# A change to a kernel

A Trainium2 kernel in Tile. Each change is traced through the code before it is run; then its result is given, and at the end why.

## The inputs

From the reference program:

~~~python
D_MODEL = 1024
BATCH = 1
SEQ = 256
DEPTH = 1
NORM_EPS = 1e-6
D_FF = 2816
ATTN_HEAD_DIM = 64
ATTN_HEADS_PER_GROUP = 4
ATTN_GROUPS = ((128, 1), (512, 4), (2048, 16))
N_ATTN_GROUPS = 3
ATTN_WIDTH = N_ATTN_GROUPS * ATTN_HEADS_PER_GROUP * ATTN_HEAD_DIM
ATTN_OUT_WIDTH = ATTN_HEADS_PER_GROUP * ATTN_HEAD_DIM
ROPE_THETA = 500000.0
ROPE_DIM = ATTN_HEAD_DIM // 4
RWKV_HEAD_DIM = 64
RWKV_WIDTH = D_MODEL
RWKV_HEADS = RWKV_WIDTH // RWKV_HEAD_DIM
DECAY_LORA = 64
ICLR_LORA = 64
GATE_LORA = 160
RWKV_GN_EPS = 64e-5
RWKV_STREAM = 3 * RWKV_WIDTH + DECAY_LORA + ICLR_LORA + GATE_LORA
IN_COLS = 3 * ATTN_WIDTH + RWKV_STREAM + 2 * D_MODEL
DEPTH_2 = 2
N_A_LAYERS = DEPTH_2 // 2
N_B_LAYERS = DEPTH_2 - N_A_LAYERS
RET_HEADS = 4
RET_QK_DIM = D_MODEL // RET_HEADS
RET_V_DIM = 2 * RET_QK_DIM
RET_CHUNK = 128
RET_ROT_BASE = 10000.0
ATT_HEADS = 8
ATT_HEAD_DIM = D_MODEL // ATT_HEADS
ROPE_DIM_2 = ATT_HEAD_DIM // 4
MOBA_BLOCK = 256
MOBA_TOPK = 3
MOBA_Q_CHUNK = 32
def setup_inputs(seed=0):
    out = dict(first_inputs(seed))
    for name, value in second_inputs(seed + 1).items():
        if name != "x":
            out[name + "_2"] = value
    return out
def setup_inputs(seed=0):
    import zlib
    import numpy as np
    out = dict(_drawn_inputs(seed))
    spreads = {}
    factors = {'gate_bias': 2.723,
     'rwkv_w2': 8.0,
     'kv_norm_2': 8.0,
     'attn_norm_2': 8.0,
     'router_group_b_2': 6.315,
     'router_expert_b_2': 6.409}
    for name, (base, spread) in spreads.items():
        noise = np.random.default_rng([zlib.crc32(name.encode()), seed]).standard_normal(out[name].shape)
        drawn = base * np.exp(spread * noise) if base else spread * noise
        out[name] = jnp.asarray(drawn.astype(out[name].dtype))
    for name, factor in factors.items():
        out[name] = (out[name] * factor).astype(out[name].dtype)
    return out
~~~

## The kernel

This version passes the check below. Parts that the changes do not touch are left out, as marked.

~~~python
from collections import deque
from contextlib import ExitStack
import concourse.bass as bass
import concourse.tile as tile
from concourse import mybir
from concourse.masks import make_identity
F32 = mybir.dt.float32
F32R = mybir.dt.float32r
AF = mybir.ActivationFunctionType
ALU = mybir.AluOpType
AX = mybir.AxisListType.X
PSUM = bass.MemoryType.PSUM
P = 128
S = 256
D = 1024
KD = D // P
# ... lines 17 to 20 left out
def weave(*gens):
    gens = list(gens)
    clock, ready, cond = 0.0, [0.0] * len(gens), [None] * len(gens)
    alive = set(range(len(gens)))
    while alive:
        free = []
        for i in sorted(alive):
            if cond[i] is not None and cond[i]():
                cond[i], ready[i] = None, clock
            if cond[i] is None:
                free.append(i)
        now = [i for i in free if ready[i] <= clock]
        if not now:
            clock = min(ready[i] for i in free)
            continue
        i = now[0]
        try:
            r = next(gens[i])
        except StopIteration:
            alive.discard(i)
            continue
        if callable(r):
            cond[i] = r
        else:
            clock += r[0]
            ready[i] = clock + r[1]
# ... lines 47 to 55 left out
class Stream:
    def __init__(self, net, blocks):
        self.net, self.blocks = net, blocks
        self.parts = []
        for i, (kind, src) in enumerate(blocks):
            _, k, cols = src.shape
# ... lines 62 to 65 left out
    def slots(self, es, name, n, **kw):
        pool = es.enter_context(
            self.net.tc.tile_pool(name=name, bufs=n, reuse_waits="tile", **kw)
# ... lines 69 to 74 left out
    def halves(self, es, name, n, **kw):
        self.hp = es.enter_context(
            self.net.tc.tile_pool(name=name, bufs=n, reuse_waits="tile", **kw)
# ... lines 78 to 95 left out
    def splits(self, upto):
        while self.split < min(upto, len(self.parts)):
# ... lines 98 to 109 left out
            _, k, cols = t.shape
# ... lines 111 to 126 left out
    def take(self, n=1):
        p = self.taken
        for q in range(p - 8, p):
            self.done.pop(q, None)
            if q >= 0 and self.blocks[self.parts[q][0]][0] == "m" and self.parts[q][0] in self.raw:
                self.tokens.append(self.raw.pop(self.parts[q][0])[1])
        self.ready()
        out = []
        for q in range(p, p + n):
            i = self.parts[q][0]
            if self.blocks[i][0] == "m":
                out.append(self.block(self.raw[i][0], i))
                self.split = max(self.split, q + 1)
            else:
                out.append(self.done[q])
        self.taken += n
        return out[0] if n == 1 else out
class Net:
    def __init__(self, ctx, tc, a):
        self.tc, self.nc, self.a, self.ctx = tc, tc.nc, a, ctx
        nc = self.nc
        self.const = ctx.enter_context(tc.tile_pool(name="const", bufs=1))
        self.small = ctx.enter_context(tc.tile_pool(name="small", bufs=4))
        self.res = ctx.enter_context(tc.tile_pool(name="res", bufs=1))
        self.xp = None
        self.ident = self.const.tile([P, P], F32, name="ident")
# ... lines 153 to 155 left out
    def pool(self, es, name, bufs=1, **kw):
        return es.enter_context(
            self.tc.tile_pool(name=name, bufs=bufs, reuse_waits="tile", **kw)
        )
    def banks(self, es, **kw):
        for name, n in kw.items():
            pool = self.pool(es, "b" + name, n, space=PSUM)
            setattr(
                self, name,
                lambda pool=pool, name=name: pool.tile([P, 512], F32, tag=name, name=name),
            )
# ... lines 167 to 170 left out
        self.before, self.ones = mk([P, P], "before"), mk([P, P], "ones")
# ... lines 172 to 188 left out
    def open_x(self):
        self.xp = self.tc.tile_pool(name="xp", bufs=1, side="right", reuse_waits="tile")
# ... lines 191 to 207 left out
    def wst(self, out, u, nk, c0, xh, xl, k0=0, start=True, stop=True):
        for k in range(nk):
            self.mm3(
                out, u.hi(k, c0, c0 + P), u.lo(k, c0, c0 + P), xh[:, k0 + k, :], xl[:, k0 + k, :],
                start and k == 0, stop and k == nk - 1,
            )
            if k % 4 == 3 or k == nk - 1:
                yield 0.33 * (k % 4 + 1), 0.0
    def wmv(self, out, u, nk, c0, c1, xh, xl, b, k0=0, start=True, stop=True):
# ... lines 217 to 233 left out
    def wide(self, ps, us, xh, xl):
        for b in range(2):
            for i, u in enumerate(us):
                yield from self.wmv(
                    ps[:, b * 256:(b + 1) * 256], u, 4, 0, 256, xh, xl, b, k0=4 * i,
                    start=i == 0, stop=i == 1,
                )
    def squares(self, scr, x, b):
        nc = self.nc
        s = [self.small.tile([P, 1], F32, tag=f"ss{h}", name=f"ss{h}") for h in range(2)]
        for h in range(2):
            c = slice(h * 512, h * 512 + 512)
            nc.scalar.activation(scr[:, b, c], x[:, b, c], AF.Square, accum_out=s[h])
            if h == 0:
                nc.vector.tensor_scalar(s[0], s[0], 1.0 / D, EPS, op0=ALU.mult, op1=ALU.add)
        nc.vector.tensor_scalar(s[1], s[1], 1.0 / D, s[0], op0=ALU.mult, op1=ALU.add)
        return s[1]
    def tsplit(self, src, n, b, hi, lo, bank):
        for c in range(0, n, 4):
            m = min(4, n - c)
            ps = bank()
            for j in range(m):
                self.nc.tensor.transpose(
                    ps[:, j * P:(j + 1) * P], src[:, b, (c + j) * P:(c + j + 1) * P], self.ident
# ... lines 258 to 262 left out
    def halves_of_x(self):
        return [
            self.res.tile([P, KD, S], F32R, tag=f"x{i}", name=f"x{i}") for i in "hl"
        ]
    def add(self, x, accs, b, scale=1.0):
        for h in range(2):
            xs = x[:, b, h * 512:(h + 1) * 512]
            self.nc.vector.scalar_tensor_tensor(
                xs, accs[2 * b + h], scale, xs, op0=ALU.mult, op1=ALU.add
            )
    def down(self, accs, u, nk, xh, xl, k0, first, last):
        for b in range(2):
            for h in range(2):
                yield from self.wmv(
                    accs[2 * b + h], u, nk, h * 512, h * 512 + 512, xh, xl, b, k0=k0,
                    start=first, stop=last,
                )
    def rope(self, pool, ps, cos, sin, out, perm):
        nc = self.nc
        r = pool.tile([P, 512], F32, tag="rr", name="rr")
        v = lambda t: t.rearrange("p (c t) -> p c t", c=2)
        nc.scalar.activation(out, v(ps), AF.Copy)
        nc.vector.stream_shuffle(v(r), out, perm)
        bc = lambda t: t.unsqueeze(1).to_broadcast([P, 2, S])
        nc.vector.tensor_tensor(out, out, bc(cos), op=ALU.mult)
        nc.vector.tensor_tensor(v(r), v(r), bc(sin), op=ALU.mult)
        nc.vector.tensor_tensor(out, out, v(r), op=ALU.add)
    def softmax(self, pool, sc, scale):
        nc = self.nc
        mx = self.small.tile([P, 1], F32, tag="mx", name="mx")
        nc.vector.tensor_reduce(mx, sc, axis=AX, op=ALU.max)
        nc.vector.tensor_scalar(mx, mx, -scale, None, op0=ALU.mult)
        sm = self.small.tile([P, 1], F32, tag="sm", name="sm")
        nc.scalar.activation(sc, sc, AF.Exp, bias=mx, scale=scale, accum_out=sm)
        rl = self.small.tile([P, 1], F32, tag="rl", name="rl")
        nc.vector.reciprocal(rl, sm)
        return rl
def kcols(w, c0, c1):
    return w[:, c0:c1].rearrange("(k p) c -> p k c", p=P)
def krows(w, r0, r1, c0=0, c1=D):
    return w[r0:r1, c0:c1].rearrange("(k p) c -> p k c", p=P)
def ffn_units(a, n):
    wg, wu, wd = (a[f"ffn{n}_w_{x}"][0] for x in ("gate", "up", "down"))
    out = []
    for f in range(0, F, 256):
        out += [("c", kcols(wg, f, f + 256)), ("c", kcols(wu, f, f + 256))]
# ... lines 309 to 311 left out
class Ffn:
    def __init__(self, net, ws, xh, xl):
        self.net, nc = net, net.nc
        es = self.es = ExitStack()
        pool = net.pool(es, "ffn", 2)
        net.banks(es, ps=4, acc=4)
        self.accs, self.scale, self.bank = [net.acc() for _ in range(4)], 0.5, net.ps
        accs = self.accs
        def up():
# ... lines 321 to 323 left out
            for _ in range(2):
                ps = net.ps()
                for j in range(2):
                    yield from net.wst(ps[:, j * S:(j + 1) * S], ws.take(), KD, 0, xh, xl)
# ... lines 328 to 333 left out
        def down(f0, h):
            for k in range(2):
                yield from net.down(
                    accs, ws.take(), 1, *h, k, f0 == 0 and k == 0, f0 + 256 == F and k == 1
                )
        prev = None
        for f0 in range(0, F, 256):
            run(up())
            if prev is not None:
                run(down(*prev))
            prev = f0, self.h
        run(down(*prev))
# ... lines 346 to 359 stand in the diff
    out += [("r", krows(a["w_o"][0], k, k + 256)) for k in range(0, D, 256)]
    return out
def two_of(w, c):
    return "c", kcols(w, c, c + 2 * P)
class Mixer:
    def __init__(self, net, ws, xh, xl, xd, gd):
        self.n, self.ws, self.xh, self.xl, self.gd = net, ws, xh, xl, gd
        self.scale = 1.0
# ... lines 368 to 393 stand in the diff
                self.pre = net.pool(ps, "prep", 2)
# ... lines 395 to 408 stand in the diff
        gates = gp.tile([P, 16, S], F32, name="gates")
        for i in range(0, 16, 4):
            nc.scalar.dma_start(gates[:, i:i + 4], self.gd[:, i:i + 4])
        net.gains(net.ctx, side="right")
        x = self.x = net.open_x()
        nc.scalar.dma_start(x, xd)
        yh, yl = (gp.tile([P, KD, S], F32R, name=f"y{i}") for i in "hl")
        dah, dal = (gp.tile([P, 2, S], F32R, name=f"da{i}") for i in "hl")
        net.halve(dah, dal, self.da)
        run(self.merge(gates, dah, dal, yh, yl))
        self.accs, self.bank = [net.acc() for _ in range(4)], net.ps
        for k in range(KD):
            run(net.down(self.accs, ws.take(), 1, self.xh, self.xl, k, k == 0, k == KD - 1))
        self.es = es
# ... lines 423 to 428 stand in the diff
        for c in range(0, KD, 2):
            net.halve(yh[:, c:c + 2], yl[:, c:c + 2], self.y[:, c:c + 2])
        for c in range(0, 16, 4):
            nc.scalar.activation(gates[:, c:c + 4], gates[:, c:c + 4], AF.Sigmoid)
        us = ws.take(2)
        for c in range(0, KD, 2):
            ps = net.ps()
            for j in range(2):
                for k, u in enumerate(us):
                    yield from net.wst(
                        ps[:, j * S:(j + 1) * S], u, 1, (c + j) * P, dah, dal, k0=k, start=k == 0, stop=k == 1
                    )
            gt = gates[:, c:c + 2, :]
            nc.vector.tensor_tensor(gt, gt, v(ps), op=ALU.mult)
        for c in range(0, KD, 2):
            ps = net.ps()
            for j in range(2):
                yield from net.wst(ps[:, j * S:(j + 1) * S], ws.take(), KD, 0, yh, yl)
            m, g1 = gates[:, KD + c:KD + c + 2, :], gates[:, c:c + 2, :]
            nc.vector.tensor_tensor(m, m, v(ps), op=ALU.mult)
            nc.vector.tensor_tensor(g1, g1, m, op=ALU.add)
# ... lines 450 to 456 stand in the diff
            ("rwkv_mu", 26), ("rwkv_k_k", 8), ("rwkv_k_a", 8), ("rwkv_a0", 8), ("rwkv_r_k", 8),
            ("rwkv_ln_w", 8), ("rwkv_ln_b", 8), ("gate_bias", 16),
        ]
        for name, n in items:
            v = a[name][0]
            if len(v.shape) == 2:
                v = v.rearrange("h d -> (h d)")
            self.pcol[name] = r
            nc.gpsimd.dma_start(nat[r:r + n, :], v[0:n * P].rearrange("(j p) -> j p", p=P))
            r += n
# ... lines 467 to 473 stand in the diff
        self.omka = self.keep.tile([P, 8], F32, name="omka")
        nc.vector.tensor_scalar(
            self.omka, self.pt[:, self.pcol["rwkv_k_a"]:self.pcol["rwkv_k_a"] + 8], -1.0, 1.0,
            op0=ALU.mult, op1=ALU.add,
        )
    def par(self, name, j, n=P):
        c = self.pcol[name] + j
        return self.pt[:n, c:c + 1]
    def shift(self, ps, m, mus, outs):
        nc = self.n.nc
        pz = self.pz[self.npz % 2]
# ... lines 485 to 491 stand in the diff
            nc.vector.scalar_tensor_tensor(
                outs[i], d[:n, i, :], mus[i], pv[:n, i, :], op0=ALU.mult, op1=ALU.add
# ... lines 494 to 503 stand in the diff
            yield from net.wst(ps[:, j * S:(j + 1) * S], ws.take(), KD, 0, self.xh, self.xl)
        self.shift(ps, 2, [self.par("rwkv_mu", 24), self.par("rwkv_mu", 25)], [self.zz, self.sg])
        ps = net.ps()
        yield from net.wst(ps[:, 0:S], ws.take(), KD, 0, self.xh, self.xl)
        self.shift(ps, 1, [self.par("mu_tail", 0, 32)], [self.sg2])
        nc.scalar.activation(self.tw[0:64, :], self.zz[0:64, :], AF.Tanh)
        nc.scalar.activation(self.sg, self.sg, AF.Sigmoid)
        nc.scalar.activation(self.sg2, self.sg2, AF.Sigmoid)
    def gate_cols(self):
        net, nc = self.n, self.n.nc
        for i in range(0, 16, 2):
            ps = net.ps()
            for j in range(2):
                yield from net.wst(
                    ps[:, j * S:(j + 1) * S], self.ws.take(), KD, 0, self.xh, self.xl
                )
            t = self.gts.tile([P, 2, S], F32, tag="gt", name="gt")
            for j in range(2):
                nc.scalar.activation(
                    t[:, j, :], ps[:, j * S:(j + 1) * S], AF.Identity,
                    bias=self.par("gate_bias", i + j),
                )
            nc.gpsimd.dma_start(self.gd[:, i:i + 2, :], t)
    def attn_setup(self, pool):
        nc, a = self.n.nc, self.n.a
        one = lambda shape, name: pool.tile(shape, F32, name=name)
        self.cos, self.sin = one([P, S], "cos"), one([P, S], "sin")
        msk = one([P, 3, S], "msk")
        self.msk = [msk[:, :, P:], msk]
        for t, name in (
            (self.cos, "c_cos1"), (self.sin, "c_sin1"), (msk, "c_dil")
        ):
# ... lines 536 to 542 stand in the diff
            ps = net.ps()
            yield from net.wide(ps, ws.take(2), self.xh, self.xl)
            nc.scalar.activation(
                self.v[:, :, g * 256:(g + 1) * 256], ps.rearrange("p (b c) -> p b c", b=2), AF.Copy
# ... lines 547 to 553 stand in the diff
                for j in range(2):
# ... lines 555 to 566 stand in the diff
                sc = pool.tile([P, 3, nk], F32, tag=f"sc{b}", name="sc")
                for g0, gn in ((0, 3),) if b == 0 else ((0, 2), (2, 1)):
                    ps = net.at()
                    pv = ps[:, :gn * nk].rearrange("p (g k) -> p g k", g=gn)
                    for g in range(gn):
                        nc.tensor.matmul(
                            pv[:, g, :], qk[r0:r0 + 64, g0 + g, 0, b * P:(b + 1) * P],
                            qk[r0:r0 + 64, g0 + g, 1, 0:nk], start=True, stop=True,
                        )
                    nc.vector.tensor_tensor(
                        sc[:, g0:g0 + gn], pv, self.msk[b][:, g0:g0 + gn], op=ALU.add
                    )
                rl = net.softmax(pool, sc.rearrange("p g k -> p (g k)"), 0.125)
                yield 0.65 * (b + 1), 2.5 + 2.0 * b
                pt = pool.tile([P, 3, b + 1, P], F32, tag=f"pt{b}", name="pt")
                flat = pt.rearrange("p g k t -> p (g k) t")
                n = 3 * (b + 1)
                for i0 in range(0, n, 4):
                    m = min(4, n - i0)
                    ps = net.at()
                    for i in range(m):
                        g, kb = divmod(i0 + i, b + 1)
                        nc.tensor.transpose(
                            ps[:, i * P:(i + 1) * P], sc[:, g, kb * P:(kb + 1) * P], net.ident
                        )
                    nc.scalar.activation(
                        flat[:, i0:i0 + m, :],
                        ps[:, :m * P].rearrange("p (i t) -> p i t", i=m), AF.Copy,
                    )
                yield 0.11 * n, 1.0
                ps = net.at()
                for i in range(n):
                    g, kb = divmod(i, b + 1)
                    col = (4 * g + h) * 64
                    nc.tensor.matmul(
                        ps[:, 0:64], flat[:, i, :], self.v[:, kb, col:col + 64],
                        start=i == 0, stop=i == n - 1,
                    )
                nc.vector.tensor_scalar(
# ... lines 606 to 613 stand in the diff
                nc.tensor.transpose(
                    ps[:, c * S + b * P:c * S + b * P + P], self.dan[:, b, c * P:(c + 1) * P], net.ident
                )
        nc.scalar.activation(self.da, ps.rearrange("p (c t) -> p c t", c=2), AF.Copy)
# ... lines 618 to 624 stand in the diff
        one = lambda shape, name: self.pool.tile(shape, F32, name=name)
        self.w2, self.a2 = pre([65, D], "w2"), pre([P, D], "a2")
        nc.gpsimd.dma_start(self.w2[0:64], a["rwkv_w2"][0])
        nc.gpsimd.dma_start(self.w2[64:65], a["rwkv_w0"][0:1])
        nc.gpsimd.dma_start(self.a2[64:P], a["rwkv_a2"][0])
        self.ld = self.dram.tile([64, 64, 64], F32, name="ld")
        self.xd = self.dram.tile([P, 32, 96], F32, name="xd")
        self.gc = one([P, 8, 4], "gc")
        self.uv = [one([P, 2, 2, 512], f"uv{i}") for i in range(2)]
    def streams(self, q):
        net = self.n
        out = []
        if q > 1:
            yield lambda: ("prep", q - 2) in self.flags
        for nm in "krv":
            ch = "rkv".index(nm) * 8 + 2 * q
            z = self.zp.tile([P, 2, S], F32, tag=f"z{nm}", name=f"z{nm}")
            ps = net.ps()
            for j in range(2):
                yield from net.wst(ps[:, j * S:(j + 1) * S], self.ws.take(), KD, 0, self.xh, self.xl)
            self.shift(
                ps, 2, [self.par("rwkv_mu", ch), self.par("rwkv_mu", ch + 1)], [z[:, 0], z[:, 1]]
            )
            out.append(z)
        self.z[q] = out
    def prep(self, q):
        net, nc, a, pre = self.n, self.n.nc, self.n.a, self.pre
        E = 0.6065306597126334
        tt = nc.vector.tensor_tensor
        mk = lambda shape, tag, bufs=None: pre.tile(shape, F32, tag=tag, name=tag, bufs=bufs)
        kept = lambda shape, tag: self.pool.tile(shape, F32, tag=tag, name=tag, bufs=8)
# ... lines 656 to 661 left out
        ps = net.rw()
        for b in range(2):
            nc.tensor.matmul(
                ps[:, b * 256:(b + 1) * 256], self.tw[:, b * P:(b + 1) * P], w2, start=True, stop=True
            )
        pa = net.rw()
        for i in range(2):
            nc.tensor.matmul(
                pa[:, i * S:(i + 1) * S], a2[64:P, i * P:(i + 1) * P], self.zz[64:P, :],
# ... lines 671 to 674 left out
        for i in range(2):
            nc.scalar.activation(
                av[:, i], pa[:, i * S:(i + 1) * S], AF.Sigmoid, bias=self.par("rwkv_a0", 2 * q + i)
            )
        sqs = []
        for i in range(2):
            sq = mk([P, S], "kk")
            nc.scalar.activation(sq, zk[:, i, :], AF.Square, scale=self.par("rwkv_k_k", 2 * q + i))
            sqs.append(sq)
        yield 1.7, 2.0
        ss = net.rw()
# ... lines 686 to 695 left out
        for i in range(2):
            cum = net.rw()
# ... lines 698 to 709 left out
        ps = net.rw()
        for b in range(2):
            nc.tensor.transpose(ps[0:4, b * P:(b + 1) * P], rs[:, b * 4:b * 4 + 4], net.ident)
# ... lines 713 to 715 left out
        bc = net.rw()
# ... lines 717 to 719 left out
        for i in range(2):
            J = 2 * q + i
# ... lines 722 to 724 left out
            nc.vector.scalar_tensor_tensor(
                kk, zk[:, i, :], self.par("rwkv_k_k", J), bc[:, i * S:(i + 1) * S],
# ... lines 727 to 729 left out
            nc.vector.tensor_scalar(
                k2, av[:, i], self.par("rwkv_k_a", J), self.omka[:, J:J + 1], op0=ALU.mult, op1=ALU.add
# ... lines 732 to 734 left out
            ra = self.ra[J] = kept([P, 4, 2, 64], "ra")
            nc.vector.scalar_tensor_tensor(
                ra[:, :, 1, :], nv(kk), -1.0, nv(fl(GE)), op0=ALU.mult, op1=ALU.mult
# ... lines 738 to 744 left out
            tt(ra[:, :, 0, :], nv(zr[:, i, :]), nv(fl(G)), op=ALU.mult)
            nc.vector.scalar_tensor_tensor(
                k2, zr[:, i, :], self.par("rwkv_r_k", J), k2, op0=ALU.mult, op1=ALU.mult
# ... lines 748 to 750 left out
        for i in range(2):
            J = 2 * q + i
            bk, k2 = bks[i]
            mt = self.mt[J] = kept([P, 8, P], "mt")
            for h in range(2):
                ps = net.rw()
                for n in range(4):
                    nc.tensor.matmul(
                        ps[:, n * P:(n + 1) * P],
                        bk[64 * h:64 * h + 64, n].rearrange("p x c -> p (x c)"),
                        self.ra[J][64 * h:64 * h + 64, n].rearrange("p x c -> p (x c)"),
                        start=True, stop=True,
                    )
                tt(
                    mt[:, h * 4:h * 4 + 4, :], ps.rearrange("p (n c) -> p n c", n=4),
# ... lines 766 to 768 left out
            for e in range(2):
                pb = 64 if e == 0 else 0
                src = mt.rearrange("p (h b e) c -> p e h b c", h=2, e=2)
# ... lines 772 to 777 left out
            bkn = self.bkn[J] = kept([P, 4, P], "bkn")
            ps = net.rw()
            for n in range(4):
                nc.tensor.transpose(
                    ps[:, n * P:(n + 1) * P], bk[:, n].rearrange("p x c -> p (x c)"), net.ident
                )
            nc.scalar.activation(bkn, ps.rearrange("p (n c) -> p n c", n=4), AF.Copy)
            ps = net.rw()
# ... lines 786 to 788 left out
            nc.scalar.activation(bon, bon, AF.Identity, bias=self.par("rwkv_ln_b", J))
            yield 0.9, 0.0
        ps = net.rw()
        for b in range(2):
            for i in range(2):
                nc.tensor.transpose(
                    ps[:, (2 * b + i) * P:(2 * b + i + 1) * P], zv[:, i, b * P:(b + 1) * P], net.ident
                )
        pv = ps.rearrange("p (b c) -> p b c", b=2)
        o = 256 * (q % 2)
        for e in range(2):
            r = slice(64 * e, 64 * e + 64)
            nc.scalar.activation(self.uv[q // 2][r, :, e, o:o + 256], pv[r], AF.Copy)
# ... lines 802 to 811 stand in the diff
            mk = lambda shape, tag: pool.tile(shape, F32, tag=tag, name=tag)
            blk = mk([P, 32, 32], "blk")
            X = mk([P, 32, 32], "X")
            eye = a["c_eye32"]
            nc.gpsimd.dma_start(
                X.rearrange("p s t -> p (s t)"), bass.AP(eye.tensor, eye.offset, [[0, P], [1, 1024]])
            )
            for i in range(2):
# ... lines 820 to 822 left out
            for s in range(31):
# ... lines 824 to 829 left out
                tt(X[:, 0:r, s + 1:], X[:, 0:r, s + 1:], tv, op=ALU.add)
# ... lines 831 to 837 left out
            ):
                for e in range(2):
                    o = 64 * (1 - e)
                    nc.gpsimd.dma_start(
                        xd[o + r.start:o + r.stop, :, c].rearrange("s i t -> i s t"),
                        src[e * 32:e * 32 + 32],
                    )
            nc.gpsimd.dma_start(wt, xd)
# ... lines 846 to 849 left out
            for g in range(0, 32, 16):
                for e in range(2):
                    pb = 64 if e == 0 else 0
                    zp = net.rw()
                    for i in range(16):
                        J, h, b = items[g + i]
                        nc.tensor.matmul(
                            zp[pb + 32:pb + 64, i * 32:i * 32 + 32],
                            mt[J][pb:pb + 32, h * 4 + 2 * b + e, 96:P], wt[pb:pb + 32, g + i, 64:96],
                            start=True, stop=True,
                        )
                    nc.vector.tensor_copy(fl(zt[pb + 32:pb + 64, g:g + 16]), zp[pb + 32:pb + 64, :])
                yield 2.5, 0.9
            for g in range(0, 32, 16):
                for e in range(2):
                    pb = 64 if e == 0 else 0
                    wp = net.rw()
                    for i in range(16):
                        nc.tensor.matmul(
                            wp[pb:pb + 32, i * 32:i * 32 + 32], zt[pb + 32:pb + 64, g + i, :],
                            wt[pb + 32:pb + 64, g + i, 32:64], start=True, stop=True,
                        )
                    nc.scalar.activation(
                        wt[pb:pb + 32, g:g + 16, 32:64],
# ... lines 874 to 883 stand in the diff
        uv, wt, gc = self.uv[half], self.wt[:, 16 * half:16 * half + 16], self.gc[:, 4 * half:4 * half + 4]
        mk = lambda shape, tag, bufs=None: pool.tile(shape, F32, tag=tag, name=tag, bufs=bufs)
        heads = [(j, h, (2 * j + h) * 64) for j in range(4) for h in range(2)]
        c = slice(half * 512, half * 512 + 512)
        g2a, g2b = mk([P, 512], "g2a"), mk([32, 512], "g2b")
        nc.gpsimd.dma_start(g2a, a["rwkv_g2"][0][0:P, c])
        nc.gpsimd.dma_start(g2b, a["rwkv_g2"][0][P:160, c])
        sts = [mk([P, 4, 2, 64], f"st{half}{i}", 1) for i in range(2)]
# ... lines 892 to 894 left out
        st = yt = None
        def add_state(o, j, n, i):
            if st is not None:
                nc.tensor.matmul(
                    o[:, j * P:(j + 1) * P], ra[j][:, n, i, :],
                    st[:, j].rearrange("p h v -> p (h v)"), start=True, stop=False,
                )
        for n in range(4):
            b, e = divmod(n, 2)
            pk, pb = (0, 64) if e == 0 else (64, 0)
            ps = net.rw()
            for j, h, c in heads:
                if h == 0:
                    add_state(ps[pb:pb + 64, :], j, n, 1)
                nc.tensor.matmul(
                    ps[pb:pb + 64, c:c + 64], mt[j][pk:pk + 64, h * 4 + n, 64:P],
# ... lines 911 to 915 left out
            ps = net.rw()
            for j, h, c in heads:
                nc.tensor.matmul(
                    ps[pb:pb + 64, c:c + 64], wt[pb:pb + 64, j * 4 + h * 2 + b, 0:64],
# ... lines 920 to 923 left out
            if n < 3:
                ps = net.rw()
                for j, h, c in heads:
                    nc.tensor.matmul(
                        ps[64 * h:64 * h + 64, j * 64:j * 64 + 64], bkn[j][:, n, 64 * h:64 * h + 64],
# ... lines 929 to 931 left out
                pv = ps[:, 0:S].rearrange("p (j v) -> p j v", j=4)
                for h in range(2):
                    r = slice(64 * h, 64 * h + 64)
                    gb = gc[r, :, n].unsqueeze(2).to_broadcast([64, 4, 64])
                    if st is None:
                        tt(new[r, :, h, :], pv[r], gb, op=ALU.mult)
                    else:
                        tt(new[r, :, h, :], pv[r], st[r, :, h, :], op=ALU.add)
                        tt(new[r, :, h, :], new[r, :, h, :], gb, op=ALU.mult)
            if e == 0:
                yt = net.yt()
            for j, h, c in heads:
                if h == 0:
                    add_state(yt[64 * e:64 * e + 64, :], j, n, 0)
                nc.tensor.matmul(
                    yt[64 * e:64 * e + 64, c:c + 64], mt[j][:, h * 4 + n, 0:64], uv[:, b, e, c:c + 64],
# ... lines 948 to 952 left out
            if e == 1:
                yield from self.groupnorm(yt, b, half * 4)
        for j in range(4):
            J = half * 4 + j
            c = slice(j * P, j * P + P)
            y = self.y[:, J, :]
            ps = net.rw()
# ... lines 960 to 963 left out
    def groupnorm(self, yt, b, J0):
        net, nc, pool = self.n, self.n.nc, self.cp
# ... lines 966 to 968 left out
        nc.vector.tensor_reduce(mu, hv(yt), axis=AX, op=ALU.add)
        nc.vector.tensor_scalar(mu, mu, 1.0 / 64, None, op0=ALU.mult)
        yc = pool.tile([P, 512], F32, tag="yc", name="yc")
        nc.vector.tensor_tensor(hv(yc), hv(yt), bc(mu), op=ALU.subtract)
# ... lines 973 to 976 left out
        nc.vector.tensor_reduce(var, hv(sq), axis=AX, op=ALU.add)
        nc.vector.tensor_scalar(var, var, 1.0 / 64, 64e-5, op0=ALU.mult, op1=ALU.add)
        nc.gpsimd.tensor_tensor(var, var, net.mhalf, op=ALU.pow)
# ... lines 980 to 982 left out
        ps = net.rw()
        for j in range(4):
            nc.tensor.transpose(ps[:, j * P:(j + 1) * P], yc[:, j * P:(j + 1) * P], net.ident)
        for j in range(4):
            y = self.y[:, J0 + j, b * P:(b + 1) * P]
            nc.vector.scalar_tensor_tensor(
                y, ps[:, j * P:(j + 1) * P], self.par("rwkv_ln_w", J0 + j), y, op0=ALU.mult, op1=ALU.add
            )
        yield 0.45, 0.0
def ret_units(a):
# ... lines 993 to 996 left out
    for h in range(4):
        out += [("c", kcols(w, c, c + 256)) for c in (h * 256, D + h * 256)]
        for c in (2 * D + h * 512, 4 * D + h * 512):
            out += [("k", kcols(w, c + i, c + i + 256)) for i in (0, 256)]
# ... lines 1001 to 1004 left out
class Retention:
    def __init__(self, net, ws, xh, xl):
        self.net, self.ws, self.xh, self.xl = net, ws, xh, xl
# ... lines 1008 to 1010 left out
        net.banks(es, ps=2, rc=2, acc=4)
        one = lambda shape, name: pool.tile(shape, F32, name=name, bufs=1)
        self.cos, self.sin, self.dec = one([P, S], "rcos"), one([P, S], "rsin"), one([P, 4, S], "dec")
# ... lines 1014 to 1016 left out
        self.got, self.yt = {}, {}
# ... lines 1018 to 1028 left out
        net, nc, ws, pool = self.net, self.net.nc, self.ws, self.pool
        for nm in "qk":
# ... lines 1031 to 1043 left out
        for nm, fn in (("v", AF.Copy), ("g", AF.Silu)):
# ... lines 1045 to 1052 left out
    def core(self, h):
        net, nc, pool = self.net, self.net.nc, self.pool
# ... lines 1055 to 1057 left out
        pt = pool.tile([P, 3 * P], F32, tag="pt", name="pt")
        ps = net.rc()
# ... lines 1060 to 1090 left out
        self.yt[h] = yh, yl
    def down(self, h):
        net = self.net
# ... lines 1094 to 1106 left out
class Moba:
    def __init__(self, net, ws, xn2, xh, xl):
        self.net, self.ws = net, ws
# ... lines 1110 to 1113 left out
        self.cos, self.sin, self.msk = one([P, S], "bcos"), one([P, S], "bsin"), one([P, S], "bmsk")
# ... lines 1115 to 1118 left out
        net.banks(es, sc=2, pv=2)
        first = ExitStack()
        net.banks(first, ps=2)
# ... lines 1122 to 1131 left out
        xh, xl = net.halves_of_x()
        for b in range(2):
            net.tsplit(xn2, KD, b, xh, xl, net.ps)
        core = [self.core(i) for i in range(2)]
# ... lines 1136 to 1150 left out
    def turned(self, dst, xh, xl, only=None):
        net = self.net
# ... lines 1153 to 1157 left out
    def core(self, par):
        net, nc, pool = self.net, self.net.nc, self.pool
        for h in range(par, 8, 2):
            yield lambda: self.qdone > h
            yield 0.0, 2.5
            pt = pool.tile([P, 3, P], F32, tag="pt", name="pt")
            scs = []
            for b in range(2):
                nk = (b + 1) * P
# ... lines 1167 to 1170 left out
                sc = pool.tile([P, nk], F32, tag=f"sc{b}", name="sc")
                nc.vector.tensor_tensor(sc, ps[:, :nk], self.msk[:, S - nk:], op=ALU.add)
                rl = net.softmax(pool, sc, float(P) ** -0.5)
# ... lines 1174 to 1206 left out
class Moe:
    def __init__(self, net, ws, x, l, settle):
        self.net, self.l = net, l
        nc, tc, a = net.nc, net.tc, net.a
        end = ws.parts[ws.taken][0] + 96
        with ExitStack() as es:
            with ExitStack() as rs:
# ... lines 1214 to 1216 left out
                xh, xl = net.halves_of_x()
# ... lines 1218 to 1250 left out
    def one(self, shape, name, dt=F32):
        return self.pool.tile(shape, dt, name=name, bufs=1)
    def route(self, rp, xn):
        net, nc, a, l = self.net, self.net.nc, self.net.a, self.l
# ... lines 1255 to 1257 left out
        for b in range(2):
            for c in range(0, KD, 4):
# ... lines 1260 to 1265 left out
                cp = nc.scalar.copy if c else nc.vector.tensor_copy
                cp(xt[:, c:c + 4, b * P:(b + 1) * P], ps.rearrange("p (c t) -> p c t", c=4))
        lg = one([P, 2, 20], "lg")
        ps = net.ps()
# ... lines 1270 to 1329 left out
        ps = net.ps()
# ... lines 1331 to 1345 left out
    def experts(self, x, rnd, fetch):
        net, nc, a, l, pool = self.net, self.net.nc, self.net.a, self.l, self.pool
# ... lines 1348 to 1357 left out
        flat = dn.rearrange("p b e s -> p b (e s)")
# ... lines 1359 to 1368 left out
        cs = pool.tile([P, 8], F32, tag="cs", name="cs", bufs=1)
        ps = net.ps()
# ... lines 1371 to 1376 left out
        pv = ps[:, 0:16].rearrange("p (e two) -> p e two", two=2)
# ... lines 1378 to 1381 left out
        def gather(p):
            xg = pool.tile([P, KD, S], F32, tag="xg", name="xg")
            for c in range(0, KD, 2):
# ... lines 1385 to 1393 left out
                cp = nc.scalar.copy if c % 4 else nc.vector.tensor_copy
# ... lines 1395 to 1457 left out
ROT8 = list(range(8, 16)) + list(range(0, 8)) + list(range(16, 32))
ROT16 = list(range(16, 32)) + list(range(0, 16))
def consts():
# ... lines 1461 to 1464 left out
    def rope(theta, half, inv, dh, reps):
        ang = t.astype(f)[None, :] * inv.astype(f)[:, None]
        cos, sin = np.ones((dh, S), f), np.zeros((dh, S), f)
        cos[:half] = cos[half:2 * half] = np.cos(ang).astype(f)
        sin[:half], sin[half:2 * half] = -np.sin(ang).astype(f), np.sin(ang).astype(f)
        return np.tile(cos, (reps, 1)), np.tile(sin, (reps, 1))
# ... lines 1471 to 1479 left out
    same = s[:, None] // 64 == s[None, :] // 64
# ... lines 1481 to 1511 left out
def body(tc, a, out, phases=None):
    nc = tc.nc
    on = lambda n: phases is None or n in phases
    with ExitStack() as ctx:
        ctx.enter_context(tc.manual_schedule())
        net = Net(ctx, tc, a)
        dp = ctx.enter_context(tc.tile_pool(name="spill", bufs=1, space=bass.MemoryType.DRAM))
        xd = dp.tile([P, 2, D], F32, name="xd")
# ... lines 1520 to 1528 left out
        ws = Stream(net, plan)
# ... lines 1530 to 1549 left out
        tiles = {}
# ... lines 1551 to 1563 left out
        def close():
            if last[0] is not None:
                last[0].es.close()
            last[0] = None
        def renorm(name, before=None, also=None):
            with ExitStack() as es:
# ... lines 1570 to 1574 left out
                xh, xl = net.halves_of_x()
# ... lines 1576 to 1669 left out
~~~

## The check

Each version is built for the chip and then run in the instruction-level simulator with its race detector on. The run must end, and the outputs must be finite and agree with the reference within bounds. A version can fail by a data race, a semaphore race, a deadlock, NaN or inf, wrong values, a read of memory that it has not written, or a refusal by the build. The simulator fills memory that was never written with NaN and refuses most reads of bytes that still belong to an earlier tile. Tile gives a tile its slot at its first write; tiles of one tag take their slots in the order in which the code first writes them, while other ready work may be reordered; a deadlock over slots is found when the kernel is built. The race detector takes semaphore waits and drains, with what follows from them, as order. Queue order serves between TensorE's matmuls and transposes, except in the row-tile case below; on another engine it does not order a compute instruction's write after an earlier compute instruction's read, whatever the distance. It also counts as data races, when nothing orders them, two engines on one PSUM bank and 32-partition quadrant, reads included; two matmuls from different row tiles of one tiling mode into one bank and quadrant; and two Pool instructions in which different Q7 cores both read or both write the same 16 partitions, the cores being counted from each operand's start partition. A wait on an engine's compute instruction covers its earlier compute instructions. Most reads of SBUF or PSUM bytes last written under another tensor's name are refused, padding included.

## Change 1, to the kernel above

~~~diff
--- before.py
+++ after.py
@@ -346,14 +346,14 @@
 def mix_units(a):
     w = a["w_in"][0]
     two = lambda c: ("c", kcols(w, c, c + 2 * P))
-    out = [("k", kcols(w, c, c + 256)) for c in range(1536, 2304, 256)]
+    out = [two(5376), ("c", kcols(w, 5632, 5632 + P))]
+    for q in range(4):
+        out += [two(2304 + i * D + 2 * q * P) for i in (1, 0, 2)]
+    out += [("k", kcols(w, c, c + 256)) for c in range(1536, 2304, 256)]
     for p in range(2):
         for g in range(3):
             c = (2 * g + p) * P
             out += [("c", kcols(w, c, c + P)), ("c", kcols(w, 768 + c, 768 + c + P))]
-    out += [two(5376), ("c", kcols(w, 5632, 5632 + P))]
-    for q in range(4):
-        out += [two(2304 + i * D + 2 * q * P) for i in (1, 0, 2)]
     out += [two(5664 + i * P) for i in range(0, 16, 2)]
     out += [("r", krows(a["attn_w_up"][0], 0, 256))]
     out += [two_of(a["rwkv_w_out"][0], c) for c in range(0, D, 256)]
@@ -368,26 +368,14 @@
         nc, tc, a = net.nc, net.tc, net.a
         self.flags = set()
         kp = self.keep = net.pool(es := ExitStack(), "mixk")
-        bs = ExitStack()
-        net.banks(bs, ps=2, rw=3, at=3)
-        self.params()
-        self.pz = [kp.tile([P, 2, S + 1], F32, name=f"pz{i}") for i in range(2)]
-        for t in self.pz:
-            nc.gpsimd.memset(t[:, :, 0:1], 0.0)
-        self.npz = 0
+        self.y = kp.tile([P, KD, S], F32, name="y")
         self.da = kp.tile([P, 2, S], F32, name="dat")
-        self.y = kp.tile([P, KD, S], F32, name="y")
         rw = ExitStack()
-        self.z, self.ra, self.mt, self.bkn = {}, {}, {}, {}
+        self.z, self.ra, self.mt, self.bkn, self.qk = {}, {}, {}, {}, {}
         with ExitStack() as zs:
+            net.banks(zs, ps=2, rw=6)
             self.zp = net.pool(zs, "zp", 2, side="right")
-            with ExitStack() as ps:
-                pool = net.pool(ps, "attn")
-                self.attn_setup(pool)
-                weave(
-                    self.attn_core(pool),
-                    self.then(self.attn_cols(pool), self.lora(), self.streams(0)),
-                )
+            self.params()
             self.pool = net.pool(rw, "rwkv")
             self.dram = net.pool(rw, "rdram", space=bass.MemoryType.DRAM)
             with ExitStack() as ps:
@@ -395,14 +383,27 @@
                 self.setup()
                 weave(
                     self.then(self.prep(0), self.prep(2)), self.then(self.prep(1), self.prep(3)),
-                    self.then(*(self.streams(q) for q in (1, 2, 3))),
-                )
-        bs.close()
+                    self.then(self.lora(), *(self.streams(q) for q in range(4))),
+                )
+        wt = self.wt = net.pool(rw, "wt").tile([P, 32, 96], F32, name="wt")
+        nc.gpsimd.memset(wt, 0.0)
+        nc.gpsimd.dma_start(self.xd, wt)
+        self.gts = net.pool(rw, "gt", 2)
+        net.banks(rw, ps=2, rw=4)
         with ExitStack() as ps:
-            self.cs = ps
-            net.banks(ps, ps=2, rw=4, yt=2)
-            self.gts = net.pool(ps, "gt", 2)
-            weave(self.solve(), self.chain(0), self.chain(1), self.gate_cols())
+            pool = net.pool(ps, "attn")
+            net.banks(ps, at=2)
+            self.attn_setup(pool)
+            gates = self.gate_cols()
+            weave(
+                self.solve(), self.attn_core(pool, 0), self.attn_core(pool, 1),
+                self.then(self.attn_cols(pool), self.part(gates, 8)),
+            )
+            self.attn_end()
+        with ExitStack() as ps:
+            self.cp = net.pool(ps, "chain", 2)
+            net.banks(ps, yt=2)
+            weave(self.chain(0), self.chain(1), gates)
         rw.close()
         net.banks(es, ps=4, acc=4)
         gp = net.pool(es, "gates")
@@ -423,6 +424,9 @@
     def then(self, *gens):
         for g in gens:
             yield from g
+    def part(self, gen, n):
+        for _ in range(n):
+            yield next(gen)
     def merge(self, gates, dah, dal, yh, yl):
         net, nc, ws = self.n, self.n.nc, self.ws
         v = lambda t: t.rearrange("p (c t) -> p c t", c=2)
@@ -450,7 +454,11 @@
             net.halve(self.xh[:, c:c + 2, :], self.xl[:, c:c + 2, :], g1)
     def params(self):
         nc, net, a = self.n.nc, self.n, self.n.a
-        nat = self.keep.tile([P, P], F32, name="pnat")
+        self.pz = [self.zp.tile([P, 2, S + 1], F32, name=f"pz{i}", bufs=1) for i in range(2)]
+        for t in self.pz:
+            nc.gpsimd.memset(t[:, :, 0:1], 0.0)
+        self.npz = 0
+        nat = self.zp.tile([P, P], F32, name="pnat", bufs=1)
         nc.gpsimd.memset(nat, 0.0)
         self.pcol, r = {}, 0
         items = [
@@ -467,7 +475,7 @@
         v = a["rwkv_mu"][0]
         nc.gpsimd.dma_start(nat[r:r + 1, 0:32], v[3328:3360].rearrange("(o p) -> o p", o=1))
         self.pcol["mu_tail"] = r
-        ps = net.at()
+        ps = net.rw()
         nc.tensor.transpose(ps[:, 0:P], nat, net.ident)
         self.pt = self.keep.tile([P, P], F32, name="pt")
         nc.vector.tensor_copy(self.pt, ps[:, 0:P])
@@ -485,7 +493,7 @@
         self.npz += 1
         pv = ps.rearrange("p (c t) -> p c t", c=2)
         nc.scalar.activation(pz[:, :m, 1:S + 1], pv[:, :m, :], AF.Copy)
-        d = self.keep.tile([P, 2, S], F32, tag="shd", name="shd")
+        d = self.zp.tile([P, 2, S], F32, tag="shd", name="shd", bufs=1)
         nc.vector.tensor_tensor(d[:, :m], pz[:, :m, 0:S], pz[:, :m, 1:S + 1], op=ALU.subtract)
         for i in range(m):
             n = outs[i].shape[0]
@@ -494,10 +502,10 @@
             )
     def lora(self):
         net, nc, ws, kp = self.n, self.n.nc, self.ws, self.keep
-        self.zz = kp.tile([P, S], F32, name="zz")
+        self.zz = self.zp.tile([P, S], F32, name="zz", bufs=1)
         self.sg = kp.tile([P, S], F32, name="sg")
         self.sg2 = kp.tile([32, S], F32, name="sg2")
-        self.tw = kp.tile([65, S], F32, name="tw")
+        self.tw = self.zp.tile([65, S], F32, name="tw", bufs=1)
         nc.gpsimd.memset(self.tw[64:65, :], 1.0)
         ps = net.ps()
         for j in range(2):
@@ -536,7 +544,6 @@
             nc.gpsimd.dma_start(t, a[name])
         self.v = one([P, 2, 768], "v")
         self.dan = one([P, 2, 256], "dan")
-        self.qk = {}
     def attn_cols(self, pool):
         net, nc, ws = self.n, self.n.nc, self.ws
         for g in range(3):
@@ -547,7 +554,7 @@
             )
         for p in range(2):
             if p:
-                yield lambda: "core0" in self.flags
+                yield lambda: {("core", 0), ("core", 1)} <= self.flags
             qk = pool.tile([P, 3, 2, S], F32, tag="qk", name="qk")
             for g in range(3):
                 ps = net.ps()
@@ -555,12 +562,12 @@
                     yield from net.wst(ps[:, j * S:(j + 1) * S], ws.take(), KD, 0, self.xh, self.xl)
                 net.rope(pool, ps, self.cos, self.sin, qk[:, g], ROT8)
             self.qk[p] = qk
-    def attn_core(self, pool):
+    def attn_core(self, pool, par):
         net, nc = self.n, self.n.nc
-        for h in range(4):
-            if h % 2 == 0:
-                yield lambda: h // 2 in self.qk
-                qk = self.qk[h // 2]
+        for h in range(par, 4, 2):
+            yield lambda: h // 2 in self.qk
+            yield 0.0, 2.0
+            qk = self.qk[h // 2]
             r0 = 64 * (h % 2)
             for b in range(2):
                 nk = (b + 1) * P
@@ -606,8 +613,9 @@
                     self.dan[:, b, h * 64:(h + 1) * 64], ps[:, 0:64], rl, None, op0=ALU.mult
                 )
                 yield 0.22 * n, 0.0
-            if h == 1:
-                self.flags.add("core0")
+            self.flags.add(("core", h))
+    def attn_end(self):
+        net, nc = self.n, self.n.nc
         ps = net.at()
         for c in range(2):
             for b in range(2):
@@ -618,7 +626,7 @@
     def setup(self):
         nc, a = self.n.nc, self.n.a
         for nm, shape in (("tri", [P, S]), ("mskm", [P, P]), ("hones", [P, P]), ("sel", [4, 2, P])):
-            t = self.pool.tile(shape, F32, name=nm)
+            t = self.pre.tile(shape, F32, name=nm, bufs=1)
             nc.gpsimd.dma_start(t, a["c_" + nm])
             setattr(self, nm, t)
         pre = lambda shape, name: self.pre.tile(shape, F32, name=name, bufs=1)
@@ -802,10 +810,7 @@
         self.flags.add(("prep", q))
         yield 0.45, 0.0
     def solve(self):
-        net, nc, a, xd = self.n, self.n.nc, self.n.a, self.xd
-        wt = self.wt = self.gts.tile([P, 32, 96], F32, name="wt", bufs=1)
-        nc.gpsimd.memset(wt, 0.0)
-        nc.gpsimd.dma_start(xd, wt)
+        net, nc, a, wt, xd = self.n, self.n.nc, self.n.a, self.wt, self.xd
         tt, ld, mt = nc.vector.tensor_tensor, self.ld, self.mt
         with ExitStack() as ss:
             pool = net.pool(ss, "solve")
@@ -874,10 +879,7 @@
                         wp[pb:pb + 32, :].rearrange("p (i c) -> p i c", c=32), AF.Copy,
                     )
                 yield 2.5, 0.9
-        self.cp = net.pool(self.cs, "chain", 2)
-        self.flags.add("solved")
     def chain(self, half):
-        yield lambda: "solved" in self.flags
         net, nc, a, pool = self.n, self.n.nc, self.n.a, self.cp
         tt = nc.vector.tensor_tensor
         ra, mt, bkn = ([t[4 * half + j] for j in range(4)] for t in (self.ra, self.mt, self.bkn))
~~~

### Trace

1. Hunks in order.
- `mix_units`: the lora blocks and the k/r/v blocks move before the v blocks and the attention blocks.
- Mixer body: `y` and `da` are created first in `mixk`. PSUM becomes `ps=2, rw=6` under `zs`, then `ps=2, rw=4` under `rw`, with `at=2` and later `yt=2` added. `wt` gets its own pool. Attention now runs as two generators beside `solve`.
- `part`: draws n yields from a generator.
- `params`, `shift`, `lora`: `pz`, `pnat`, `shd`, `zz`, `tw` move to `zp`. The transpose bank changes from `at` to `rw`.
- `attn_cols`: the wait is now for both `("core", 0)` and `("core", 1)`.
- `attn_core(pool, par)`: one generator per head parity, tags `sc0`, `sc1`, `pt0`, `pt1`, plus a separate `attn_end`.
- `setup`: the constants move to `pre`.
- `solve`/`chain`: the "solved" flag and the late opening of `cp` are removed.

2. Weight order. Does each `take` meet its block? `lora` takes two parts of `two(5376)` and one of 5632. `streams(q)` takes two parts each for k, r, v, and the plan lists `for i in (1, 0, 2)` at `2304 + i * D`, which is k, r, v. `attn_cols` then takes 3 x 2 and 2 x 3 x 2 parts, and gates follow. `solve` prints no `take`, and `part(gates, 8)` runs after `attn_cols` inside one `then`. The order agrees.

3. PSUM counts. Under `zs` 2 + 6 = 8. Under `rw` 2 + 4, plus `at=2`, is 8. After `attn` closes, `yt=2` makes 8. After `rw.close()`, 4 + 4 = 8. No phase exceeds 8 banks.

4. Gate generator across the pool boundary. Each `wst` with nk=8 yields at k=3 and k=7, so two trips of j make 4 yields per i, and 32 in all. `part(gates, 8)` stops at the last yield of i=2, before its activations. Its `ps` bank comes from `net.banks(rw, ps=2, rw=4)`, which stays open, and `gts` is also in `rw`. The second weave resumes it, and `next` never meets the end. Closed.

5. Lora before prep. Can `prep(0)` read `self.zz` before it exists? `prep(1)` already had to wait for `self.z[1]`, and that wait falls in left-out lines 656-661. The same body serves q=0, and `self.z[0]` is set after `lora` in the `then`. The printed reads of `zz` and `tw` are all in `prep`, inside `zs`. `sg` and `sg2`, set in `lora` and needed for the output gate, remain in `keep`. Whether a left-out line of `solve` or `chain` reads `tri`, `mskm`, `hones` or `sel` cannot be seen.

6. Pool nesting. `solve` opens its pool on top of `attn` and closes it when it ends, before `attn` closes. `wt` and `gt` lie below. `self.cp` opens after `attn` is gone. With the first weave complete, the removed "solved" wait is covered by trace order, and data dependencies through `wt` stay tracked. Closed.

7. Two attention cores on one pool. The pool is `net.pool(ps, "attn")`, with `bufs=1` by default. `sc = pool.tile([P, 3, nk], F32, tag=f"sc{b}", name="sc")` and `pt` give no `bufs`, so each tag has a single slot. Formerly one generator used each tile up before making the next. Now a core yields between writing `sc` and transposing it: `yield 0.65 * (b + 1), 2.5 + 2.0 * b`. Question: does the other core write the same tag in that gap, and can the slot still be freed?

8. Weave by hand, heads 0 and 1, `solve` ignored, time 0 when both have their 2.0 delay behind them.
- Core 0, b=0 scores: clock 0.65, ready 3.15.
- Core 1, b=0 scores: clock 1.30, ready 3.80.
- Core 0 transposes at 3.15: clock 3.48, ready 4.48.
- Core 1 transposes at 3.80: clock 4.13, ready 5.13.
- Core 0 PV at 4.48: clock 5.14, ready 5.14; it has the lower index and continues with b=1 scores: clock 6.44, ready 10.94.
- Core 1 PV: clock 7.10; then core 1 b=1 scores, at 7.10.

Core 1 therefore traces its `sc1` write well before core 0's `sc1` transposes.

9. The b=0 case. Core 1's add into `sc0` needs core 0's `sc0` released, hence core 0's three transposes. Those need one `at` bank. Core 0's score bank was freed by its own add, and core 1 holds only the other. The transposes can run, the slot is freed, and core 1 goes on. For `pt0`, core 1's copy waits for core 0's PV, whose `at` bank was freed by core 0's own copy. That is a delay only. A one-slot tag alone does not close a cycle here.

10. The b=1 case. nk=256 and the groups are `((0, 2), (2, 1))`, so each core takes two `at` tiles for its scores. Core 0 fills both banks, its two adds empty them into `sc1`, and it yields. Core 1 then takes both `at` slots:
- its first matmuls fill one bank, and the add that would empty it is the first write of the second `sc1` tile;
- its third-group matmul fills the other bank, and the add that empties it also writes that `sc1` tile.

Both adds need the only `sc1` slot, which is core 0's until core 0's six transposes have read it. Those start with `ps = net.at()`, the next tile of tag `at` in code order. It needs one of the two banks, both belonging to core 1's earlier tiles. The cycle: core 0's transposes wait for an `at` slot; the `at` slots wait for core 1's adds; these wait for the `sc1` slot; that waits for core 0's transposes.

11. Could reordering break it? Tiles of one tag are first written in code order, so core 0's transposes cannot take an `at` slot ahead of core 1's score tiles. The cycle runs through slots and data alone, so no engine order opens it. Formerly one core had three `at` banks and finished its transposes before the next score tiles.

12. Could `solve` spread the cores apart? It has index 0 and adds clock such as `yield 2.5, 0.9`; its loop yields are left out. Core 0 stays away from its `sc1` for 4.5 after its b=1 scores, and core 1 needs only PV (0.66) before its own. With a 2.5 stretch of `solve` between, 3.2 have passed, still under 4.5. `attn_cols` waits for both cores, so it does not intervene. Heads 2 and 3 repeat the pairing. The overlap is very likely whatever `solve` yields.

13. Space. `attn` (about 30 KiB) now lies beside `rwkv`, `wt`, `gt` and the `solve` pool. The stream's slots are left out, so no total can be formed. A refusal for space is possible and unshown.

14. Weighing. Weight order, bank counts, the paused gate generator and the moved tiles close. Left-out readers of the moved constants and the space total are only possibilities. The slot cycle between single-slot `sc1` and the two `at` banks follows from printed lines and is met when the kernel is built. The forecast is a deadlock found by the build.

Verdict before the run: it deadlocks (chance of passing: 7 in 100).

### Result

The version deadlocked.

~~~text
DeadlockException: Deadlock detected!
Tile wa_4193 (needed by I-4194, InstDMACopy from kernel.py::92) is waiting for a slot of tag 'wa' (without tag= or offset=, a tile's tag is its name) of pool 'wa' (bufs=2); all of that tag's slots are held by wa_3943, wa_3982.
Tile sc_4098 (needed by I-4102, InstTensorTensor from kernel.py::583) is waiting for a slot of tag 'sc1' of pool 'attn' (bufs=1); all of that tag's slots are held by sc_4078.
Tile at_4114 (needed by I-4115, InstMatmult from kernel.py::596) is waiting for a slot of tag 'at' (without tag= or offset=, a tile's tag is its name) of pool 'bat' (bufs=2); all of that tag's slots are held by at_4099, at_4103.
If the tiles on a line above must be live at the same time, raise bufs= for their tag or give some of them another tag.
  line 1669, in kernel: with tile.TileContext(nc) as tc:
~~~

## Trying a fix

Step 10 found it: `sc_4098` waits for `sc_4078` in `sc1`; `at_4114`, a transpose bank, waits for `at_4099` and `at_4103`. Cores need separate slots. `pt1` allows the same cycle, its two copies stranding both banks. Tags by `par` mend both; sharing them over `b` saves space.

~~~diff
--- before.py
+++ after.py
@@ -572,5 +572,5 @@
             for b in range(2):
                 nk = (b + 1) * P
-                sc = pool.tile([P, 3, nk], F32, tag=f"sc{b}", name="sc")
+                sc = pool.tile([P, 3, nk], F32, tag=f"sc{par}", name="sc")
                 for g0, gn in ((0, 3),) if b == 0 else ((0, 2), (2, 1)):
                     ps = net.at()
@@ -586,5 +586,5 @@
                 rl = net.softmax(pool, sc.rearrange("p g k -> p (g k)"), 0.125)
                 yield 0.65 * (b + 1), 2.5 + 2.0 * b
-                pt = pool.tile([P, 3, b + 1, P], F32, tag=f"pt{b}", name="pt")
+                pt = pool.tile([P, 3, b + 1, P], F32, tag=f"pt{par}", name="pt")
                 flat = pt.rearrange("p g k t -> p (g k) t")
                 n = 3 * (b + 1)
~~~

Neither core now waits for the other's score or `pt` slot. Within one core, b=0 transposes and PV precede the b=1 writes, and each `at` tile is emptied before the next yield. Slots grow from 9 to 12 KiB per partition, so `attn` gains 3 KiB. The unshown space total, and faults in the left-out `solve` lines or later phases that the deadlock hid, remain the risks; a pass is more likely than not. Chance of passing: 73 in 100.

The patched version was refused by the build.

~~~text
ValueError: Not enough space for pool "solve" with 9 kb per partition, max_allocated=0 in MemoryType.SB. There was 8.90625 kb per partition left
  Pool allocated at kernel.py:157
  line 1670, in kernel: body(tc, args, out)
  line 1517, in body: with ExitStack() as ctx:
~~~

### A second try, on top of the first

The first fault no longer shows: this refusal precedes scheduling, so whether the first cause was right is not yet tested, but its patch took 3 KiB too freely. Pool `solve` asks for 9 kb per partition and finds 8.90625, short by 96 bytes. The tags by `par` made four slots of 3 KiB, 12 where 9 stood, in `attn`, under which change 1 newly nests `solve`. A repair must save 96 bytes without joining the cores' slots again. `dan` holds 2 KiB in `attn`, while `gts` has two 2 KiB `gt` slots and the part of `gate_cols` traced before `attn_end` writes only one `gt` tile, i=0. The tile for i=2 is made in the second weave. So `dan` can take the idle `gt` slot.

~~~diff
--- before.py
+++ after.py
@@ -544,5 +544,5 @@
             nc.gpsimd.dma_start(t, a[name])
         self.v = one([P, 2, 768], "v")
-        self.dan = one([P, 2, 256], "dan")
+        self.dan = self.gts.tile([P, 2, 256], F32, tag="gt", name="dan")
     def attn_cols(self, pool):
         net, nc, ws = self.n, self.n.nc, self.ws
~~~

`attn` falls by 2 KiB, leaving about 10.9 for the 9 of `solve`, and `gts` does not grow. `dan` is written whole, read last by `attn_end`'s transposes, and only then needed by a later `gt` tile, so no slot cycle forms. Later phases' space, the stream's slots and left-out lines of `solve` could still hide a deadlock or race. These stay unshown, and a pass is more likely than not. Chance of passing: 77 in 100.

The patched version passed the check.

The pass confirms that tags by `par`, with `dan` in a `gt` slot, break the cycle and fit the space (the patched version was not run on a chip). It cures the fault for the check and adds no general ordering. No run tested the `pt` tags alone. Given up is a little freedom: a core's b=1 tiles reuse its b=0 slots, and `dan` leaves `gate_cols` one free `gt` slot until `attn_end`.

## Why change 1 failed

The first half of the rule comes from the check's text: a tag's slots go out in the code's order of first writes; the other half is that a slot returns only after its tile's last use. Before the change one `attn_core` generator ran every head and b in order, with `at=3`, so it finished with a score tile before making the next. The second rule comes from the refusal: pools open together must fit in one partition of SBUF.

On a chip. The build stops while the instructions are being ordered, so no program exists and nothing reaches a chip.

The trace in hindsight. Steps 8 and 10 decided it, and the clocks recount correctly.

Step 5 is false in "The printed reads of `zz` and `tw` are all in `prep`": `lora` also reads `self.zz` in its Tanh activation, likewise inside `zs`, so nothing hangs on it.

Step 5's wait on `self.z[1]` and its doubt about the moved constants rested on left-out lines. The patched version leaves those constants where the change put them, and in its run the check found no early read of `zz` and no late read of a moved constant. Step 12 left `solve`'s loop yields open and called the overlap very likely, which the build of change 1 confirmed.

Step 13's 30 KiB recounts, and its worry about space was near the mark. Change 1 alone leaves 11.90625 KiB for a `solve` pool of 9, so it was the first try's extra 3 KiB that ran over.

To carry over. When one generator is split into several that share tags with few slots and a few PSUM banks, check at each yield whether another can take every bank for a tile whose evacuation needs the slot still held. Giving each generator its own tags removed that cycle here, but the added slots must be counted against the pools open at the same time.
